# A change to a kernel

A Trainium2 kernel in raw Bass. Each change is traced through the code before it is run; then its result is given, and at the end why.

## The inputs

From the reference program:

~~~python
D_MODEL = 1024
BATCH = 1
SEQ = 256
DEPTH = 1
DEC_BATCH = 1
DEC_SEQ = 64
PAST_LEN = 256
CHUNK = 64
QBLOCK = 128
RMS_EPS = 1e-6
SSM_GROUPS = 32
SSM_GROUP_CH = 16
SSM_WIDTH = SSM_GROUPS * SSM_GROUP_CH
SSM_STATE = 64
DT_MIN = 0.001
DT_MAX = 0.1
MLA_HEADS = 8
QK_NOPE = 64
QK_ROPE = 32
QK_HEAD = QK_NOPE + QK_ROPE
V_HEAD = 64
Q_LORA = 384
KV_LORA = 256
ROPE_BASE = 10000.0
MLA_WIDTH = MLA_HEADS * V_HEAD
MEM_TOKENS = 256
MEM_HEADS = 4
MEM_HEAD = 128
MEM_WIDTH = MEM_HEADS * MEM_HEAD
N_BRANCHES = 3
IN_WIDTH = SSM_WIDTH + Q_LORA + KV_LORA + QK_ROPE + MEM_WIDTH + N_BRANCHES * D_MODEL
N_EXPERT_GROUPS = 4
EXPERTS_PER_GROUP = 8
N_EXPERTS = N_EXPERT_GROUPS * EXPERTS_PER_GROUP
TOP_K_IN_GROUP = 2
EXPERT_FF = 256
kernel_name = "hybrid_s5_mla_memxattn_hiermoe_stream_step"
~~~

The reference program's inputs, by name, type and shape:

~~~text
x_prompt: float32 [1, 256, 1024]
x_sample: float32 [1, 64, 1024]
cache_mla_ckv: float32 [1, 1, 256, 256]
cache_mla_kpe: float32 [1, 1, 256, 32]
cache_ssm_re: float32 [1, 1, 32, 64]
cache_ssm_im: float32 [1, 1, 32, 64]
cache_mem_k: float32 [1, 1, 256, 4, 128]
cache_mem_v: float32 [1, 1, 256, 4, 128]
mem_prompt: float32 [1, 256, 1024]
g_attn: float32 [1, 1024]
w_in: float32 [1, 1024, 4768]
ssm_a_re: float32 [1, 32, 64]
ssm_a_im: float32 [1, 32, 64]
ssm_log_dt: float32 [1, 32]
ssm_b_re: float32 [1, 32, 64, 16]
ssm_b_im: float32 [1, 32, 64, 16]
ssm_c_re: float32 [1, 32, 16, 64]
ssm_c_im: float32 [1, 32, 16, 64]
ssm_d: float32 [1, 512]
w_glu: float32 [1, 512, 2048]
g_qlat: float32 [1, 384]
w_uq: float32 [1, 384, 768]
g_kvlat: float32 [1, 256]
w_ukv: float32 [1, 256, 1024]
g_qn: float32 [1, 96]
g_kn: float32 [1, 96]
w_o_mla: float32 [1, 512, 1024]
g_mem: float32 [1, 1024]
w_mem_kv: float32 [1, 1024, 1024]
g_mqn: float32 [1, 128]
g_mkn: float32 [1, 128]
w_o_mem: float32 [1, 512, 1024]
w_out: float32 [1, 1024, 1024]
g_ffn: float32 [1, 1024]
w_rg: float32 [1, 1024, 4]
b_rg: float32 [1, 4]
w_re: float32 [1, 1024, 32]
b_re: float32 [1, 4, 8]
w_e1: float32 [1, 32, 1024, 256]
w_e3: float32 [1, 32, 1024, 256]
w_e2: float32 [1, 32, 256, 1024]
~~~

## The kernel

This version passes the check below. Parts that the changes do not touch are left out, as marked.

~~~python
import math
from contextlib import ExitStack
import numpy as np
import concourse.bass as bass
from concourse import mybir
F32 = mybir.dt.float32
U32 = mybir.dt.uint32
I32 = mybir.dt.int32
ALU = mybir.AluOpType
ACT = mybir.ActivationFunctionType
AX = mybir.AxisListType
D = 1024
KD = D // 128
SEQ, DEC, PAST, MEMT = 256, 64, 256, 256
TOK = SEQ + DEC
TILES = [(0, 128), (128, 128), (256, 64)]
NT = len(TILES)
G, CH, ST = 32, 16, 64
GP = G // 2
WIN, NWIN = 64, TOK // 64
H, NOPE, ROPE, QK, VH = 8, 64, 32, 96, 64
QL, KVL = 384, 256
MH, MD = 4, 128
EPS = 1e-6
SCALE_MLA = 1.0 / math.sqrt(QK)
SCALE_MEM = 1.0 / math.sqrt(MD)
NEG = -1e30
NG, EPG = 4, 8
NE, FF = NG * EPG, 256
B = 64
NJ = (TOK - 1) // B
NOV = (2 * TOK - NE) // B
NBLK = NE + NOV
FILLS = [(f, min(128, NBLK * B - f)) for f in range(NE * B, NBLK * B, 128)]
KEYS = [(0, 128), (128, 128), (256, 128), (384, 128), (512, 64)]
KEY_OF_TILE = [0, 1, 4]
# ... lines 37 to 49 left out
def constants():
    c = np.zeros((128, NCONST), np.float32)
    def put(name, value):
        a, b = CONST[name]
        c[:, a:b] = np.asarray(value, np.float32).reshape(128, b - a)
# ... lines 55 to 68 left out
    put("iotab", np.tile(np.arange(B), (128, 1)))
    put("iotablk", np.tile(np.arange(NBLK), (128, 1)))
    put("iotae", np.tile(np.arange(NE), (128, 1)))
    put("sel_b", np.stack([p // ST == 0, p // ST == 1], 1))
    even = (p // CH) % 2 == 0
    put("sel_c", np.stack([even, ~even, -1.0 * even, -1.0 * ~even], 1))
    put("valid", np.stack([p < n for _, n in TILES], 1))
# ... lines 76 to 83 stand in the diff
    SLOT_OF.extend(slots)
over_d("gateC", KD, 128, (1, 2, 0))
CHUNKS += [("ukv", 2, H * (NOPE + VH)), ("uq", 3, H * QK)]
SLOT_OF += [1, 2]
over_d("outC", 4, 128, (0, 0, 0))
# ... lines 89 to 93 left out
CHUNK_NO = {c[0]: n for n, c in enumerate(CHUNKS)}
WSLOTS, WSLOT = 3, 3072
FORMER = [max((m for m in range(n) if SLOT_OF[m] == SLOT_OF[n]), default=None) for n in range(len(CHUNKS))]
MEM_UNITS = [("mem", t, h, 2) for t in range(NT) for h in (0, 2)]
MLA_UNITS = ([("mla", 0, h, 4) for h in (0, 4)] + [("mla", 1, h, 2) for h in (0, 2, 4, 6)]
             + [("mla", 2, h, 1) for h in range(H)])
KQ_UNITS = [("k", j, half) for j in range(5) for half in (0, 1)] + [("q", t, half) for t in range(NT) for half in (0, 1)]
KQ_LAG, KQ_BUFS = 2, 4
RING = 5
def key_blocks(unit):
    kind, t = unit[0], unit[1]
# ... lines 105 to 107 left out
def attention_order(units):
    for n in range(len(units) + 2):
        if n < len(units):
            yield "S", n
        if 1 <= n <= len(units):
            yield "PT", n - 1
        if n >= 2:
# ... lines 115 to 176 stand in the diff
    return "dve" if unit[0].startswith("out") else "act"
# ... lines 178 to 188 stand in the diff
        if t < NT:
            out += [(("wout", g, t), "dve") for g in range(3)]
# ... lines 191 to 194 left out
UNITS = units_in_order()
UNIT_NO = {k: n for n, (k, _) in enumerate(UNITS)}
def last_use():
    out = {f"u{n}": ("u", 2 * n + 1) for n in range(2)}
    out |= {c: (c, NT - 1) for c in ("ql", "kv", "qm0", "qm1")}
    out |= {c: (c, 1) for c in ("mk0", "mk1", "mv0", "mv1")}
    out |= {"ukv": ("kq", 9), "uq": ("kq", len(KQ_UNITS) - 1)}
    for g, (d0, nd) in enumerate(DGROUPS):
        for br in "CB":
            out |= {f"gate{br}{g}": (f"gate{br}", d0 + nd - 1), f"out{br}{g}": (f"out{br}", d0 + nd - 1)}
# ... lines 205 to 212 stand in the diff
NORM_HEADS = {"x": 1, "m": 1, "ql": 1, "ck": 1, "qm": MH, "mk": MH, "kq": 4, "f": 1}
def norm_rows(key):
    kind, n = key
    if kind == "m" or kind == "mk":
        return 128
    if kind == "kq":
        what, j, _ = KQ_UNITS[n]
        return KEYS[j][1] if what == "k" else TILES[j][1]
    return TILES[n][1]
class Steps:
    def __init__(self, eng, own):
        self.eng, self.own, self.count = eng, own, {}
    def mark(self, ins, sem=None, by=1):
        sem = self.own if sem is None else sem
        ins.then_inc(sem, by)
        self.count[sem] = self.count.get(sem, 0) + by
        return sem, self.count[sem]
# ... lines 230 to 232 left out
def build(nc, a, o, scratch):
    ctx = ExitStack()
    with ctx:
        def sem(name):
            return ctx.enter_context(nc.semaphore(name))
        def alloc(stack, name, shape, dt=F32):
            return stack.enter_context(nc.sbuf_tensor(name, shape, dt))
# ... lines 240 to 264 left out
        pre = ExitStack()
        hT = alloc(pre, "hT", [128, KD, TOK])
        uT = alloc(pre, "uT", [128, 4, TOK])
        oTmem = alloc(pre, "oTmem", [128, 4, TOK])
        oTmla = alloc(pre, "oTmla", [128, 4, TOK])
        v = overlay(pre, [("qlat", [128, NT, QL]), ("ckv", [128, 5, KVL + ROPE])], [("gateA", [128, KD, TOK])])
        qlat, ckv, gateA = v["qlat"], v["ckv"], v["gateA"]
        gsmall = alloc(pre, "gsmall", [128, QL + KVL + 2 * QK + 2 * MD])
        s5par = alloc(pre, "s5par", [128, 5, GP])
        s5tmp = alloc(pre, "s5tmp", [128, 24, GP])
# ... lines 275 to 280 stand in the diff
        rotB = alloc(pre, "rotB", [128, 2, TOK])
        rotC = alloc(pre, "rotC", [128, 2, TOK])
        hS = alloc(pre, "hS", [128, 2, 2, TOK])
        carry = alloc(pre, "carry", [128, 2, 3, 4])
        finals = alloc(pre, "finals", [128, 2, 2, GP])
# ... lines 286 to 290 left out
        Hn, bbar, btmp, KQ, ropet, gateB, mtmp = (v[k] for k in ("Hn", "bbar", "btmp", "KQ", "ropet", "gateB", "mtmp"))
# ... lines 292 to 296 left out
        kv = [("mk", [128, 2, 2, 512]), ("mv", [128, 2, 2, 512]), ("qmem", [128, NT, MH * MD])]
        v = overlay(pre, kv + [("mem", [128, 2, D]), ("memT", [128, KD, MEMT])],
# ... lines 299 to 308 stand in the diff
        moe = ExitStack()
        ctx.enter_context(moe)
        h2 = alloc(moe, "h2", [128, NT, D])
        h2T = alloc(moe, "h2T", [128, KD, TOK])
# ... lines 313 to 341 left out
        PS = ctx.enter_context(nc.psum_tensor("PS", [128, 8, 512], F32))
        BU, YB = 5, 7
# ... lines 344 to 346 left out
        ident = const("ident")
        rope = const("rope").rearrange("p (n c d) -> p n c d", n=3, c=2)
        g_ql = gsmall[:, 0:QL]
        g_kv = gsmall[:, QL:QL + KVL]
        o1 = QL + KVL
        g_qn, g_kn = gsmall[:, o1:o1 + QK], gsmall[:, o1 + QK:o1 + 2 * QK]
        g_mq, g_mk = gsmall[:, o1 + 2 * QK:o1 + 2 * QK + MD], gsmall[:, o1 + 2 * QK + MD:]
# ... lines 354 to 367 left out
        def emptied_at(n):
            who = UNITS[n][1]
            return s["emptied_" + who], sum(1 for _, w in UNITS[:n + 1] if w == who)
        def chunk(name, kt, cols):
            return W[SLOT_OF[CHUNK_NO[name]]][:, 0:kt * cols].rearrange("p (k n) -> p k n", k=kt)
        def chunk_view(name):
            _, kt, cols = CHUNKS[CHUNK_NO[name]]
            return chunk(name, kt, cols)
        def chunk_source(name):
            w_in = a["w_in"][0].rearrange("(p k) n -> p k n", k=KD)
            w_mem = a["w_mem_kv"][0].rearrange("(p k) n -> p k n", k=KD)
            dst = chunk_view(name)
# ... lines 380 to 414 left out
        def _(sp):
            st = Steps(sp, None)
            stored = []
            def store(dst, src):
                stored.append(st.mark(sp.dma_start(dst, src), s["stored"], 16))
            def load_chunk(n):
                if FORMER[n] is not None:
                    sp.wait_ge(s["psum_full"], UNIT_NO[LAST_USE[CHUNKS[FORMER[n]][0]]] + 1)
                for dst, src in chunk_source(CHUNKS[n][0]):
                    sp.dma_start(dst, src).then_inc(chunk_loaded[SLOT_OF[n]], 16)
# ... lines 425 to 438 left out
            for n in range(2):
                sp.dma_start(mem[:, n, :], a["mem_prompt"][0][128 * n:128 * n + 128, :]).then_inc(s["mem_loaded"], 16)
# ... lines 441 to 450 left out
            for dst, name in ((g_ql, "g_qlat"), (g_kv, "g_kvlat"), (g_qn, "g_qn"), (g_kn, "g_kn"), (g_mq, "g_mqn"), (g_mk, "g_mkn")):
                sp.dma_start(dst, a[name][0].partition_broadcast(128)).then_inc(s["gains_loaded"], 16)
            for n in range(2):
                r = slice(128 * n, 128 * n + 128)
                sp.dma_start(ckv[:, 2 + n, 0:KVL], a["cache_mla_ckv"][0][0][r, :]).then_inc(s["cache_loaded"], 16)
                sp.dma_start(ckv[:, 2 + n, KVL:], a["cache_mla_kpe"][0][0][r, :]).then_inc(s["cache_loaded"], 16)
                sp.dma_start(mk[:, 1, n, :], a["cache_mem_k"][0][0][r].rearrange("t h d -> t (h d)")).then_inc(s["cache_loaded"], 16)
                sp.dma_start(mv[:, 1, n, :], a["cache_mem_v"][0][0][r].rearrange("t h d -> t (h d)")).then_inc(s["cache_loaded"], 16)
# ... lines 459 to 476 stand in the diff
                sp.dma_start(X[0:n, t, :], xp[f:f + n, :] if t < 2 else xs).then_inc(s["x_again"], 16)
            sp.wait_ge(s["h_ready"], NT)
            sp.dma_start(grow[:], a["g_ffn"][0].partition_broadcast(128)).then_inc(s["gffn_loaded"], 16)
            sp.wait_ge(s["finals_out"], 1)
# ... lines 481 to 534 left out
        def _(pe):
            mm = nc.tensor.matmul
            def begin(key):
                n = UNIT_NO[key]
                if n >= RING:
                    pe.wait_ge(*emptied_at(n - RING))
# ... lines 541 to 543 left out
            def use(name):
                sem_, value = chunk_loaded_at(name)
                pe.wait_ge(sem_, value)
                return chunk_view(name)
            def emptied(key):
                pe.wait_ge(*emptied_at(UNIT_NO[key]))
# ... lines 550 to 562 left out
            def token_major(key, w, c0, cols, lhs, f, n, kt):
                out = begin(key)
                for k in range(kt):
                    ins = mm(out[0:n, 0:cols], lhs[:, k, f:f + n], w[:, k, c0:c0 + cols], start=(k == 0), stop=(k == kt - 1))
                end(ins)
            emptied(("xT", NT - 1, 1))
            for m in range(4):
                w = use(f"u{m // 2}")
                feature_major(("u", m), w, 128 * (m % 2), hT, KD)
            pe.wait_ge(s["s5_raw_ready"], 1)
            out = begin("par")
# ... lines 574 to 583 stand in the diff
                    out = begin(("memT", t, g))
                    for k in range(4):
# ... lines 586 to 596 stand in the diff
                    src = (bpad[:, n, 4 * t:4 * t + 4].rearrange("p q g c -> p (q g c)") if n < 2
                           else cpad[:, n - 2, t].rearrange("p g s -> p (g s)"))
                    ins = nc.tensor.transpose(out[:, 128 * t:128 * t + 128], src, ident)
                end(ins)
            def s5_y(q):
                t, r = q // 4, 32 * (q % 4)
                pe.wait_ge(s["h_state"], q + 1)
                if q % 4 == 0 and t > 0:
                    pe.wait_ge(s["y_skipped"], t)
                for c in range(2):
                    ins = mm(PS[r:r + 32, YB, 0:TOK], wC[:, c, t, r:r + 32], hS[:, q % 2, c, :], start=(c == 0), stop=(c == 1))
                ins.then_inc(s["y_full"], 1)
            def s5_turn(q):
# ... lines 610 to 612 left out
                else:
                    pe.wait_ge(s["bu_free"], q)
# ... lines 615 to 619 left out
            def memory_keys(src, kt):
                if src == 0:
                    pe.wait_ge(s["mk_ready"], kt + 1)
# ... lines 623 to 628 left out
            def memory_queries(t):
                f, n = TILES[t]
                pe.wait_ge(s["qm_ready"], t + 1)
                out = begin(("qmT", t))
                for h in range(MH):
                    ins = nc.tensor.transpose(out[:, n * h:n * h + n], qmem[0:n, t, MD * h:MD * h + MD], ident[0:n, 0:n])
                end(ins)
# ... lines 636 to 642 stand in the diff
                        emptied((kind, "O", max(k for k, x in enumerate(units) if x[1] == m)))
                        for j in range(4):
                            ins = nc.tensor.transpose(out[:, n * j:n * j + n], O[0:n, m, 128 * j:128 * j + 128], ident[0:n, 0:n])
# ... lines 646 to 682 left out
            def query_latents(t):
                f, n = TILES[t]
                pe.wait_ge(s["ql_ready"], t + 1)
# ... lines 686 to 689 left out
            def key_latents(j):
# ... lines 691 to 693 left out
                else:
                    pe.wait_ge(s["ck_ready"], KEY_OF_TILE.index(j) + 1)
# ... lines 696 to 699 left out
            def latents_up(m):
                what, j, half = KQ_UNITS[m]
# ... lines 702 to 709 left out
            def heads_transposed(m):
                what, j, half = KQ_UNITS[m]
# ... lines 712 to 717 left out
            def branch(kind, d):
                g = min(d // 3, 2)
                col = 128 * (d - DGROUPS[g][0])
                if kind.startswith("gate"):
                    feature_major((kind, d), use(f"{kind}{g}"), col, hT, KD)
                else:
# ... lines 724 to 744 stand in the diff
                    w = use(f"glu{g}")
                    feature_major(("glug", d), w, 128 * (nd + d - d0), uT, 4)
                    feature_major(("gluv", d), w, 128 * (d - d0), uT, 4)
# ... lines 748 to 791 left out
            def up(slot, par, e, first, turn):
                pe.wait_ge(expert_loaded[slot], 16 * LOADS * (turn + 1))
# ... lines 794 to 847 left out
        def _(act):
            st = Steps(act, s["act_step"])
            fn = nc.scalar.activation
            junk_at = [None] * 4
            def full(key):
                act.wait_ge(s["psum_full"], UNIT_NO[key] + 1)
                return bank(key)
            def empty(dst, src, func=ACT.Copy, **kw):
                return st.mark(fn(dst, src, func, **kw), s["emptied_act"])
            def sumsq(key, srcs, *after):
                n = norm_rows(key)
                st.after(*after)
                for h, src in enumerate(srcs):
                    w = src.free_size()
                    parts = [h % 4] if w <= 256 else [0, 1, 2, 3]
                    for m in {junk_at[q] for q in parts if junk_at[q]}:
                        st.after(m)
                    q = parts[0]
                    ins = fn(junk[0:n, 256 * q:256 * q + w], src, ACT.Square, accum_out=sums[0:n, NORM_NO[key], h:h + 1])
                    m = st.mark(ins, s["sums_ready"] if h == len(srcs) - 1 else None)
                    for q in parts:
                        junk_at[q] = m
# ... lines 870 to 881 left out
            for m in range(4):
                empty(uT[:, m, :], full(("u", m))[:, 0:TOK])
            empty(s5par[:].rearrange("p n q -> p (n q)"), full("par")[:, 0:5 * GP])
            act.wait_ge(s["s5_scaled"], 1)
            fn(s5tmp[:, 2, :], s5tmp[:, 0, :], ACT.Exp).then_inc(s["s5_mag_ready"], 1)
# ... lines 887 to 915 stand in the diff
                f, n = TILES[t]
                empty(qmT[:, :, f:f + n], full(("qmT", t))[:, 0:MH * n].rearrange("p (h n) -> p h n", h=MH))
            def attention(kind, units, step, m):
                unit0, oT = (0, oTmem) if kind == "mem" else (len(MEM_UNITS), oTmla)
# ... lines 920 to 927 left out
                if step == "S":
# ... lines 929 to 931 left out
                    scale = 1.0 if kind == "mla" and t < 2 else SCALE_MEM if kind == "mem" else SCALE_MLA
# ... lines 933 to 944 left out
            def query_latents(t):
# ... lines 946 to 949 left out
            def key_latents(j):
                f, n = KEYS[j]
                empty(ckT[:, :, f:f + n], full(("ckT", j))[:, 0:2 * n].rearrange("p (k n) -> p k n", k=2))
            def latents_up(m):
                what, j, half = KQ_UNITS[m]
                src = full(("kq", m))
                dst = KQ[:, m % KQ_BUFS]
# ... lines 957 to 967 left out
            def heads_transposed(m):
                what, j, half = KQ_UNITS[m]
                f, n = KEYS[j] if what == "k" else TILES[j]
                dst = kT if what == "k" else qT
                if (what, j, half) == ("q", 0, 0):
# ... lines 973 to 980 stand in the diff
                elif kind in run:
                    run[kind](*which)
                elif kind.startswith("gate"):
                    if (kind, which[0]) == ("gateA", 0):
# ... lines 985 to 998 stand in the diff
                    act.wait_ge(*emptied_at(UNIT_NO["gluv", d - 2]))
                empty(gsig[:, d % 2, :], src[:, 0:TOK], ACT.Tanh, scale=0.5)
            for t, (f, n) in enumerate(TILES):
                act.wait_ge(*emptied_at(UNIT_NO["wout", 2, t]))
# ... lines 1003 to 1006 left out
            fn(ex4[:, 1], ex4[:, 0], ACT.Exp).then_inc(s["logits_exp"], 1)
            act.wait_ge(s["logits_in"], 2)
            fn(rs[:, 5, :], rs[:, 4, :], ACT.Exp).then_inc(s["logits_exp"], 1)
            def x_copy(par, e, first):
# ... lines 1011 to 1013 left out
                fn(xT[:, par].rearrange("p k n -> p (k n)"), PS[:, par, 0:KD * B], ACT.Copy).then_inc(s["xt_ready"], 1)
            def gate(par, e, first):
# ... lines 1016 to 1020 left out
            def y_copy(par, e, first):
# ... lines 1022 to 1024 left out
                fn(yb[:, par, 0:512], PS[0:B, 4 + 2 * par, :], ACT.Copy).then_inc(s["y_act"], 1)
# ... lines 1026 to 1040 left out
            with act.Fori(0, NOV) as i:
                with act.If(i < blocks):
                    act.wait_ge(s["ov_xt_full"], i + 1)
                    fn(xT[:, 0].rearrange("p k n -> p (k n)"), PS[:, 0, 0:KD * B], ACT.Copy).then_inc(s["ov_xt_ready"], 1)
                    act.wait_ge(s["ov_ab"], i + 1)
                    fn(tg[:, 0].rearrange("p j n -> p (j n)"), PS[:, 2, 0:2 * B], ACT.Tanh, scale=0.5).then_inc(s["ov_tanh"], 1)
# ... lines 1047 to 1049 left out
                    fn(yb[:, 0, 0:512], PS[0:B, 4, :], ACT.Copy).then_inc(s["ov_y_act"], 1)
        @block.vector
        def _(dve):
            st = Steps(dve, s["dve_step"])
            V_ = nc.vector
            def full(key):
                dve.wait_ge(s["psum_full"], UNIT_NO[key] + 1)
                return bank(key)
            def link(ins, sem_=None):
                st.after(st.mark(ins, sem_))
            def norm(key):
                dve.wait_ge(s["rstd_ready"], NORM_NO[key] + 1)
                return rstd[0:norm_rows(key), NORM_NO[key], 0:NORM_HEADS[key[0]]]
            def scaled_rows(dst, src, r, gain, ready):
                V_.scalar_tensor_tensor(dst, src, r, gain, ALU.mult, ALU.mult).then_inc(ready, 1)
            def scaled_heads(rows_, key, heads, gain, ready):
                n = norm_rows(key)
                r = norm(key)
                for h in range(heads):
                    ins = V_.scalar_tensor_tensor(rows_[:, h, :], rows_[:, h, :], r[:, h:h + 1], gain[0:n], ALU.mult, ALU.mult)
                    if h < heads - 1:
                        st.mark(ins)
                return ins
# ... lines 1073 to 1075 left out
            gmem = memT[:, 0:4, :].rearrange("p k n -> p (k n)")
            dve.wait_ge(s["mem_loaded"], 16 * 3)
            for t in range(2):
                scaled_rows(mem[:, t, :], mem[:, t, :], norm(("m", t)), gmem, s["mem_ready"])
# ... lines 1080 to 1094 stand in the diff
                cb = cosT[:, q, None, :].broadcast_to([128, NWIN, WIN])
                sb_ = sinT[:, q, None, :].broadcast_to([128, NWIN, WIN])
# ... lines 1097 to 1103 left out
                m4 = st.mark(V_.tensor_tensor(win(rotB[:, 1]), win(re), sb_, ALU.mult), s["bu_free"])
# ... lines 1105 to 1127 left out
                dst = hS[:, q % 2]
# ... lines 1129 to 1139 left out
                st.mark(V_.tensor_copy(finals[:, :, :, q].rearrange("p s c -> p c s"), dst[:, :, SEQ - 1:TOK:DEC]), s["finals_copied"])
                if q % 4 == 0 and q > 0:
                    y_skip(q // 4 - 1)
            def y_skip(t):
                dve.wait_ge(s["y_full"], 4 * t + 4)
                V_.scalar_tensor_tensor(uT[:, t, :], uT[:, t, :], dskip[:, t:t + 1], PS[:, YB, 0:TOK], ALU.mult, ALU.add)\
                    .then_inc(s["y_skipped"], 1)
            dve.wait_ge(s["params_loaded"], 16 * 7)
            def attention(kind, units, step, m):
                if step not in ("S", "O"):
                    return
                unit0 = 0 if kind == "mem" else len(MEM_UNITS)
                _, t, h0, nh = units[m]
                n = TILES[t][1]
                nk = sum(key_blocks(units[m]))
                w = soft[0:n, (unit0 + m) % 4]
                if step == "S":
                    src = full((kind, "S", m))[0:n, 0:nh * nk]
                    heads = src.rearrange("p (h k) -> p h k", h=nh)
                    if kind == "mla" and t < 2:
                        mask = const(f"mask{t}")[0:n, None, :].broadcast_to([n, nh, nk])
                        link(V_.scalar_tensor_tensor(heads, heads, SCALE_MLA, mask, ALU.mult, ALU.add))
                        V_.tensor_reduce(w[:, 0, 0:nh], heads, AX.X, ALU.max, negate=True).then_inc(s["scores_max"], 1)
                    else:
                        link(V_.tensor_reduce(w[:, 0, 0:nh], heads, AX.X, ALU.max, negate=True))
                        V_.tensor_scalar(w[:, 0, 0:nh], w[:, 0, 0:nh], SCALE_MEM if kind == "mem" else SCALE_MLA, None, ALU.mult)\
                            .then_inc(s["scores_max"], 1)
                else:
                    dv = MD if kind == "mem" else VH
                    src = full((kind, "O", m))[0:n, 0:nh * dv].rearrange("p (h d) -> p h d", h=nh)
                    link(V_.reciprocal(w[:, 2, 0:nh], w[:, 1, 0:nh]))
                    st.mark(V_.tensor_tensor(O[0:n, t, dv * h0:dv * (h0 + nh)].rearrange("p (h d) -> p h d", h=nh), src,
                                             w[:, 2, 0:nh, None].broadcast_to([n, nh, dv]), ALU.mult), s["emptied_dve"])
            def heads_up(m):
                what, j, half = KQ_UNITS[m]
# ... lines 1175 to 1186 left out
            def gated(kind, d):
                src = full((kind, d))[:, 0:TOK]
                if kind == "outC":
                    dve.wait_ge(*emptied_at(UNIT_NO["gateC", d]))
                    link(V_.scalar_tensor_tensor(mergedT[:, d, :], mergedT[:, d, :], 1.0, src, ALU.add, ALU.mult), s["emptied_dve"])
                else:
                    dve.wait_ge(*emptied_at(UNIT_NO["gateB", d]))
# ... lines 1194 to 1217 stand in the diff
                m = mtmp[:, d % 2, :]
                link(V_.scalar_tensor_tensor(m, gsig[:, d % 2, :], 1.0, src, ALU.add, ALU.mult), s["emptied_dve"])
                if d == 0:
                    dve.wait_ge(*emptied_at(UNIT_NO["gateA", KD - 1]))
# ... lines 1222 to 1343 left out
            def y_copy(par, e, first):
# ... lines 1345 to 1347 left out
                V_.tensor_copy(yb[:, par, 512:], PS[0:B, 5 + 2 * par, :]).then_inc(s["y_dve"], 1)
# ... lines 1349 to 1359 left out
            with dve.Fori(0, NOV) as i:
                with dve.If(i < blocks):
# ... lines 1362 to 1366 left out
                    V_.tensor_copy(yb[:, 0, 512:], PS[0:B, 5, :]).then_inc(s["ov_y_dve"], 1)
# ... lines 1368 to 1373 left out
        def _(pool):
            st = Steps(pool, s["pool_step"])
            g_ = nc.gpsimd
            def link(ins, sem_=None):
                st.after(st.mark(ins, sem_))
            def norms(first, last):
                for n in range(first, last):
                    key = NORMS[n]
                    rows_, heads = norm_rows(key), NORM_HEADS[key[0]]
                    pool.wait_ge(s["sums_ready"], n + 1)
                    link(g_.tensor_scalar(means[0:rows_, n, 0:heads], sums[0:rows_, n, 0:heads], 1.0 / NORM_WIDTH[key[0]], EPS, ALU.mult, ALU.add))
# ... lines 1385 to 1391 stand in the diff
            tt, ts = g_.tensor_tensor, g_.tensor_scalar
            link(tt(tmp[0], are, dt, ALU.mult), s["s5_scaled"])
            link(tt(tmp[1], aim, dt, ALU.mult))
            two_pi = 2 * math.pi
# ... lines 1396 to 1427 left out
            pool.wait_ge(s["psum_full"], UNIT_NO["xT", NT - 1, 1] + 1)
# ... lines 1429 to 1435 left out
                st.mark(ts(bpad[:, c, :, 0, :], bbar[:, c], const("sel_b")[:, 0:1], None, ALU.mult))
                st.mark(ts(bpad[:, c, :, 1, :], bbar[:, c], const("sel_b")[:, 1:2], None, ALU.mult), s["s5_padded"])
# ... lines 1438 to 1443 stand in the diff
            n = 1
            while n < WIN:
                t1 = flat[:, 0:GP * n].rearrange("p (q j) -> p q j", q=GP)
                t2 = flat[:, 512:512 + GP * n].rearrange("p (q j) -> p q j", q=GP)
# ... lines 1448 to 1452 left out
                st.mark(tt(t1, s0, cn, ALU.mult))
                link(tt(t2, c0, sn, ALU.mult))
# ... lines 1455 to 1461 stand in the diff
                if e >= 2:
                    pool.wait_ge(s["xt_full"], e - 1)
# ... lines 1464 to 1508 left out
~~~

## The check

Each version is built for the chip and then run in the instruction-level simulator with its race detector on. The run must end, and the outputs must be finite and agree with the reference within bounds. A version can fail by a data race, a semaphore race, a deadlock, NaN or inf, wrong values, a read of memory that it has not written, or a refusal by the build. The simulator fills memory that was never written with NaN and refuses most reads of bytes that still belong to an earlier tile. The race detector takes semaphore waits and drains, with what follows from them, as order. Queue order serves between TensorE's matmuls and transposes, except in the row-tile case below; on another engine it does not order a compute instruction's write after an earlier compute instruction's read, whatever the distance. It also counts as data races, when nothing orders them, two engines on one PSUM bank and 32-partition quadrant, reads included; two matmuls from different row tiles of one tiling mode into one bank and quadrant; and two Pool instructions in which different Q7 cores both read or both write the same 16 partitions, the cores being counted from each operand's start partition. A wait on an engine's compute instruction covers its earlier compute instructions. Most reads of SBUF or PSUM bytes last written under another tensor's name are refused, padding included.

## Change 1, to the kernel above

~~~diff
--- before.py
+++ after.py
@@ -76,8 +76,8 @@
     put("tokid", np.stack([np.where(p < n, p + f, 0) for f, n in TILES], 1))
     put("half", np.full((128, 8), -0.5))
     return c
-CHUNKS = [("u0", KD, 256), ("u1", KD, 256), ("ql", KD, QL), ("kv", KD, KVL + ROPE), ("qm0", KD, 256),
-          ("qm1", KD, 256), ("mk0", KD, 256), ("mk1", KD, 256), ("mv0", KD, 256), ("mv1", KD, 256)]
+CHUNKS = [("u0", KD, 256), ("u1", KD, 256), ("qm0", KD, 256), ("qm1", KD, 256), ("mk0", KD, 256),
+          ("mk1", KD, 256), ("mv0", KD, 256), ("mv1", KD, 256), ("ql", KD, QL), ("kv", KD, KVL + ROPE)]
 SLOT_OF = [n % 3 for n in range(len(CHUNKS))]
 def over_d(name, kt, per_tile, slots):
     CHUNKS.extend((f"{name}{g}", kt, per_tile * nd) for g, (d0, nd) in enumerate(DGROUPS))
@@ -115,62 +115,96 @@
             yield "O", n - 2
             if n - 1 == len(units) or units[n - 1][1] != units[n - 2][1]:
                 yield "OT", units[n - 2][1]
+PACE = 19.0
+def cost(step):
+    return {"qm0": 3.4, "qm1": 3.4, "mk0": 3.4, "mk1": 3.4, "mv0": 3.4, "mv1": 3.4, "ql": 5.1, "kv": 3.8, "gateC": 4.3,
+            "gateB": 4.3, "gateA": 4.3, "outC": 2.1, "outB": 2.1, "kq": 2.2, "mem": 2.2, "mla": 2.0}.get(step[0], 0.5)
 def middle():
-    out, fills, turns = [], [], iter(range(GP))
-    beats = 0
-    def beat():
-        nonlocal beats
-        if beats % S5_EVERY == 0:
-            out.extend(("turn", q) for q in [next(turns, None)] if q is not None)
-        beats += 1
+    out, fills, later = [], [], []
+    spent, turn = 0.0, 0
+    def put(*step):
+        nonlocal spent, turn
+        out.append(step)
+        spent += cost(step)
+        if later:
+            out.append(later.pop(0))
+        if started and turn < GP and spent >= turn * PACE:
+            out.append(("turn", turn))
+            if turn % 4 == 0 and turn > 0:
+                gelu_of(turn // 4 - 1)
+            turn += 1
+    def gelu_of(t):
+        later.extend((stage, t) for stage in ("z0", "z1", "z2", "z3"))
     def fill(n=1):
         for _ in range(n):
             if fills:
-                out.append(fills.pop(0))
-    def attention(kind, units, order_fill):
+                put(*fills.pop(0))
+    def attention(kind, units, each):
         for step, m in attention_order(units):
-            out.append((kind, step, m))
+            put(kind, step, m)
             if step == "S":
-                beat()
-                fill(order_fill)
-    fills = [("gateC", d) for d in range(KD)]
-    for src in range(2):
+                fill(each)
+    started = False
+    for name in ("qm0", "qm1"):
+        for t in range(NT):
+            put(name, t)
+    for name in ("mk0", "mk1"):
+        for t in range(2):
+            put(name, t)
+    for n in range(4):
+        put("s5T", n)
+    for t in range(NT):
+        put("norm_qm", t)
+    started, spent = True, 0.0
+    for name in ("mv0", "mv1"):
+        for t in range(2):
+            put(name, t)
+        for t in range(2) if name == "mv0" else ():
+            put("norm_mk", t)
+    fills = [("ql", t) for t in range(NT)] + [("kv", t) for t in range(NT)] + [("gateC", d) for d in range(KD)]
+    for t in range(NT):
+        put("qmT", t)
+    for src in (1, 0):
         for kt in range(2):
-            out.append(("mkT", src, kt))
-            beat()
+            put("mkT", src, kt)
+            fill()
+    attention("mem", MEM_UNITS, 2)
     for t in range(NT):
-        out.append(("qmT", t))
-        beat()
-        if t < 2:
-            fill()
-    attention("mem", MEM_UNITS, 1)
+        put("norm_ql", t)
+        put("norm_ck", t)
     fill(KD)
     fills = [("outC", d) for d in range(KD)]
     for t in range(NT):
-        out.append(("qlT", t))
-        beat()
+        put("qlT", t)
     for j in range(len(KEYS)):
-        out.append(("ckT", j))
-        beat()
+        put("ckT", j)
     for n in range(len(KQ_UNITS) + KQ_LAG):
         if n < len(KQ_UNITS):
-            out.append(("kq", n))
+            put("kq", n)
         if n % 2 == 1:
             fill()
         if n >= KQ_LAG:
-            out.append(("kqT", n - KQ_LAG))
-        beat()
+            put("kqT", n - KQ_LAG)
     fill(KD)
     fills = [("gateB", d) for d in range(KD)] + [("gateA", d) for d in range(KD)]
     attention("mla", MLA_UNITS, 1)
+    while turn < GP:
+        put("turn", turn)
+        if turn % 4 == 0:
+            gelu_of(turn // 4 - 1)
+        turn += 1
+        fill(1)
+    put("last_y")
+    gelu_of(3)
+    fill(1)
+    put("finals")
     fill(KD)
     for d in range(KD):
-        out.append(("outB", d))
-        beat()
-    out.extend(("turn", q) for q in turns)
+        put("outB", d)
+    out.extend(later)
     return out
-S5_EVERY = 4
 MIDDLE = middle()
+NOT_UNITS = ("turn", "norm_qm", "norm_mk", "norm_ql", "norm_ck", "z0", "z1", "z2", "z3", "last_y", "finals")
 def emptier(unit):
     if unit[0] in ("mem", "mla"):
         return {"S": "act", "PT": "act", "O": "dve", "OT": "act"}[unit[1]]
@@ -178,11 +212,8 @@
 def units_in_order():
     out = [(("xT", t, g), "act") for t in range(NT) for g in range(2)]
     out += [(("u", m), "act") for m in range(4)] + [("par", "act")]
-    out += [((c, t), "act") for c in ("ql", "kv", "qm0", "qm1") for t in range(NT)]
     out += [(("memT", t, g), "act") for t in range(2) for g in range(2)]
-    out += [((c, t), "act") for c in ("mk0", "mk1", "mv0", "mv1") for t in range(2)]
-    out += [(("s5T", n), "act") for n in range(4)]
-    out += [(step, emptier(step)) for step in MIDDLE if step[0] != "turn"]
+    out += [(step, emptier(step)) for step in MIDDLE if step[0] not in NOT_UNITS]
     for d in range(KD):
         out += [(("glug", d), "act"), (("gluv", d), "dve")]
     for t in range(NT + 1):
@@ -205,8 +236,8 @@
         out |= {f"glu{g}": ("gluv", d0 + nd - 1), f"gateA{g}": ("gateA", d0 + nd - 1), f"wout{g}": ("wout", g, NT - 1)}
     return out
 LAST_USE = last_use()
-NORMS = ([("x", t) for t in range(NT)] + [("m", t) for t in range(2)] + [("ql", t) for t in range(NT)]
-         + [("ck", t) for t in range(NT)] + [("qm", t) for t in range(NT)] + [("mk", t) for t in range(2)]
+NORMS = ([("x", t) for t in range(NT)] + [("m", t) for t in range(2)] + [("qm", t) for t in range(NT)]
+         + [("mk", t) for t in range(2)] + [("ql", t) for t in range(NT)] + [("ck", t) for t in range(NT)]
          + [("kq", n) for n in range(len(KQ_UNITS))] + [("f", t) for t in range(NT)])
 NORM_NO = {k: n for n, k in enumerate(NORMS)}
 NORM_WIDTH = {"x": D, "m": D, "ql": QL, "ck": KVL, "qm": MD, "mk": MD, "kq": QK, "f": D}
@@ -275,6 +306,7 @@
         cosT = alloc(pre, "cosT", [128, GP, WIN])
         sinT = alloc(pre, "sinT", [128, GP, WIN])
         wB = alloc(pre, "wB", [128, 2, 4, 128])
+        gelu = alloc(pre, "gelu", [128, 2, TOK])
         wC = alloc(pre, "wC", [128, 2, 4, 128])
         dskip = alloc(pre, "dskip", [128, 4])
         rotA = alloc(pre, "rotA", [128, 2, TOK])
@@ -299,10 +331,10 @@
                     kv + [("mkT", [128, 2, MH, MEMT]), ("qmT", [128, MH, TOK])],
                     [("ckT", [128, 2, 576]), ("qlT", [128, 3, TOK]), ("V", [128, 5, 512]),
                      ("kT", [128, H, 576])],
-                    [("gelu", [128, 4, TOK]), ("finrow", [GP, 4, 128]), ("gsig", [128, 2, TOK])])
+                    [("finrow", [GP, 4, 128]), ("gsig", [128, 2, TOK])])
         mem, memT, mk, mv, qmem, mkT, qmT = (v[k] for k in ("mem", "memT", "mk", "mv", "qmem", "mkT", "qmT"))
         ckT, qlT, V, kT = (v[k] for k in ("ckT", "qlT", "V", "kT"))
-        gelu, finrow, gsig = (v[k] for k in ("gelu", "finrow", "gsig"))
+        finrow, gsig = v["finrow"], v["gsig"]
         mergedT = alloc(pre, "mergedT", [128, KD, TOK])
         W = [alloc(pre, f"W{i}", [128, WSLOT]) for i in range(WSLOTS)]
         pre.close()
@@ -459,18 +491,21 @@
             sp.wait_ge(s["x0_loaded"], 16)
             for f, n in FILLS:
                 sp.dma_start(scratch["y"][f:f + n, :], X0[0:n, 0, :]).then_inc(s["y_filled"], 16)
-            for n in range(3, CHUNK_NO["mv1"] + 1):
+            for n in range(3, CHUNK_NO["kv"] + 1):
+                load_chunk(n)
+            for t in range(2):
+                sp.wait_ge(s["mk_ready"], t + 1)
+                sp.wait_ge(*emptied_at(UNIT_NO["mv1", t]))
+                store(o["mem_k"][128 * t:128 * t + 128, :], mk[:, 0, t, :])
+                store(o["mem_v"][128 * t:128 * t + 128, :], mv[:, 0, t, :])
+            for n in range(CHUNK_NO["gateC0"], CHUNK_NO["gateC2"] + 1):
                 load_chunk(n)
             for t, (f, n) in enumerate(TILES):
                 sp.wait_ge(s["ck_ready"], t + 1)
                 j = KEY_OF_TILE[t]
                 store(o["ckv_p"][f:f + n, :] if t < 2 else o["ckv_s"], ckv[0:n, j, 0:KVL])
                 store(o["kpe_p"][f:f + n, :] if t < 2 else o["kpe_s"], ckv[0:n, j, KVL:])
-            for t in range(2):
-                sp.wait_ge(s["mk_ready"], t + 1)
-                store(o["mem_k"][128 * t:128 * t + 128, :], mk[:, 0, t, :])
-                store(o["mem_v"][128 * t:128 * t + 128, :], mv[:, 0, t, :])
-            for n in range(CHUNK_NO["gateC0"], CHUNK_NO["glu0"]):
+            for n in range(CHUNK_NO["ukv"], CHUNK_NO["glu0"]):
                 load_chunk(n)
             sp.wait_ge(s["psum_full"], UNIT_NO["mla", "S", len(MLA_UNITS) - 1] + 1)
             for t, (f, n) in enumerate(TILES):
@@ -574,10 +609,6 @@
             for n in range(5):
                 ins = nc.tensor.transpose(out[:, GP * n:GP * n + GP], s5raw[:, n, :], ident[0:GP, 0:GP])
             end(ins)
-            for name in ("ql", "kv", "qm0", "qm1"):
-                w = use(name)
-                for t, (f, n) in enumerate(TILES):
-                    token_major((name, t), w, 0, CHUNKS[CHUNK_NO[name]][2], hT, f, n, KD)
             for t in range(2):
                 pe.wait_ge(s["mem_ready"], t + 1)
                 for g in range(2):
@@ -586,11 +617,10 @@
                         ins = nc.tensor.transpose(out[:, 128 * k:128 * k + 128], mem[:, t, 4 * g + k::KD], ident)
                     end(ins)
             emptied(("memT", 1, 1))
-            for name in ("mk0", "mk1", "mv0", "mv1"):
-                w = use(name)
-                for t in range(2):
-                    token_major((name, t), w, 0, 256, memT, 128 * t, 128, KD)
-            for n in range(4):
+            def projection(name, t):
+                f, n = TILES[t] if name[0] != "m" else (128 * t, 128)
+                token_major((name, t), use(name), 0, CHUNKS[CHUNK_NO[name]][2], memT if name[0] == "m" else hT, f, n, KD)
+            def s5_operand(n):
                 pe.wait_ge(s["s5_padded"], n + 1)
                 out = begin(("s5T", n))
                 for t in range(4):
@@ -636,7 +666,7 @@
             def attention(kind, units, step, m):
                     mem_ = kind == "mem"
                     if (step, m) == ("S", 0):
-                        emptied(("qmT", NT - 1) if mem_ else ("kqT", len(KQ_UNITS) - 1))
+                        emptied(("mkT", 0, 1) if mem_ else ("kqT", len(KQ_UNITS) - 1))
                     out = begin((kind, step, m))
                     if step == "OT":
                         n = TILES[m][1]
@@ -724,21 +754,25 @@
                     if d == 0:
                         emptied(("mem" if kind == "outC" else "mla", "OT", NT - 1))
                     feature_major((kind, d), use(f"{kind}{g}"), col, oTmem if kind == "outC" else oTmla, 4)
+            def last_states():
+                pe.wait_ge(s["finals_copied"], GP)
+                pe.wait_ge(s["bu_free"], GP)
+                for n in range(4):
+                    ins = nc.tensor.transpose(PS[0:GP, BU, 128 * n:128 * n + 128], finals[:, n // 2, n % 2, :], ident)
+                ins.then_inc(s["finals_full"], 1)
             run = {"turn": s5_turn, "mkT": memory_keys, "qmT": memory_queries, "qlT": query_latents, "ckT": key_latents,
-                   "kq": latents_up, "kqT": heads_transposed}
+                   "kq": latents_up, "kqT": heads_transposed, "s5T": s5_operand, "finals": last_states}
             for kind, *which in MIDDLE:
                 if kind in ("mem", "mla"):
                     attention(kind, MEM_UNITS if kind == "mem" else MLA_UNITS, *which)
                 elif kind in run:
                     run[kind](*which)
-                else:
+                elif kind.startswith(("gate", "out")):
                     branch(kind, *which)
-            s5_y(GP - 1)
-            pe.wait_ge(s["finals_copied"], GP)
-            pe.wait_ge(s["bu_free"], GP)
-            for n in range(4):
-                ins = nc.tensor.transpose(PS[0:GP, BU, 128 * n:128 * n + 128], finals[:, n // 2, n % 2, :], ident)
-            ins.then_inc(s["finals_full"], 1)
+                elif kind in CHUNK_NO:
+                    projection(kind, *which)
+                elif kind == "last_y":
+                    s5_y(GP - 1)
             pe.wait_ge(s["z_ready"], 4)
             for g, (d0, nd) in enumerate(DGROUPS):
                 for d in range(d0, d0 + nd):
@@ -887,29 +921,31 @@
             act.wait_ge(s["s5_reduced"], 1)
             fn(s5tmp[:, 5, :], s5tmp[:, 4, :], ACT.Sin).then_inc(s["s5_sin_ready"], 1)
             fn(s5tmp[:, 6, :], s5tmp[:, 4, :], ACT.Sin, scale=0.5).then_inc(s["s5_sin_ready"], 1)
-            copied = [empty(qlat[0:n, t, :], full(("ql", t))[0:n, 0:QL]) for t, (f, n) in enumerate(TILES)]
-            for t, (f, n) in enumerate(TILES):
-                sumsq(("ql", t), [qlat[0:n, t, :]], copied[t])
-            copied = [empty(ckv[0:n, KEY_OF_TILE[t], :], full(("kv", t))[0:n, 0:KVL + ROPE]) for t, (f, n) in enumerate(TILES)]
-            for t, (f, n) in enumerate(TILES):
-                sumsq(("ck", t), [ckv[0:n, KEY_OF_TILE[t], 0:KVL]], copied[t])
-            for c in range(2):
-                copied = [empty(qmem[0:n, t, 256 * c:256 * c + 256], full((f"qm{c}", t))[0:n, 0:256]) for t, (f, n) in enumerate(TILES)]
-            for t, (f, n) in enumerate(TILES):
-                sumsq(("qm", t), [qmem[0:n, t, MD * h:MD * h + MD] for h in range(MH)], copied[t])
             act.wait_ge(s["mem_ready"], 2)
             for t in range(2):
                 for g in range(2):
                     empty(memT[:, 4 * g:4 * g + 4, 128 * t:128 * t + 128],
                           full(("memT", t, g)).rearrange("p (k n) -> p k n", k=4))
-            for name, dst in (("mk", mk), ("mv", mv)):
-                for c in range(2):
-                    copied = [empty(dst[:, 0, t, 256 * c:256 * c + 256], full((f"{name}{c}", t))[:, 0:256]) for t in range(2)]
-            for t in range(2):
-                sumsq(("mk", t), [mk[:, 0, t, MD * h:MD * h + MD] for h in range(MH)], copied[t])
-            for n in range(4):
-                dst = wB[:, n] if n < 2 else wC[:, n - 2]
-                empty(dst.rearrange("p t s -> p (t s)"), full(("s5T", n)))
+            def projection(name, t):
+                what, c = name[0:2], int(name[2:] or 0)
+                src = full((name, t))
+                if what in ("mk", "mv"):
+                    m = empty((mk if what == "mk" else mv)[:, 0, t, 256 * c:256 * c + 256], src[:, 0:256])
+                    if name == "mk1":
+                        sumsq(("mk", t), [mk[:, 0, t, MD * h:MD * h + MD] for h in range(MH)], m)
+                    return
+                n = TILES[t][1]
+                if what == "ql":
+                    sumsq(("ql", t), [qlat[0:n, t, :]], empty(qlat[0:n, t, :], src[0:n, 0:QL]))
+                elif what == "kv":
+                    dst = ckv[0:n, KEY_OF_TILE[t], :]
+                    sumsq(("ck", t), [dst[:, 0:KVL]], empty(dst, src[0:n, 0:KVL + ROPE]))
+                else:
+                    m = empty(qmem[0:n, t, 256 * c:256 * c + 256], src[0:n, 0:256])
+                    if c == 1:
+                        sumsq(("qm", t), [qmem[0:n, t, MD * h:MD * h + MD] for h in range(MH)], m)
+            def s5_operand(n):
+                empty((wB[:, n] if n < 2 else wC[:, n - 2]).rearrange("p t s -> p (t s)"), full(("s5T", n)))
             def memory_keys(src, kt):
                 empty(mkT[:, src, :, 128 * kt:128 * kt + 128], full(("mkT", src, kt)).rearrange("p (h n) -> p h n", h=MH))
             def memory_queries(t):
@@ -973,8 +1009,19 @@
                     act.wait_ge(s["y_filled"], 16 * len(FILLS))
                 empty(dst[0:QK, 4 * half:4 * half + 4, f:f + n],
                       full(("kqT", m))[0:QK, 0:4 * n].rearrange("p (h n) -> p h n", h=4))
-            run = {"mkT": memory_keys, "qmT": memory_queries, "qlT": query_latents, "ckT": key_latents,
-                   "kq": latents_up, "kqT": heads_transposed}
+            def last_states():
+                act.wait_ge(s["finals_full"], 1)
+                st.mark(fn(finrow[:].rearrange("q n p -> q (n p)"), PS[0:GP, BU, :], ACT.Copy), s["finals_out"])
+            def y_squared(t):
+                act.wait_ge(s["y_skipped"], t + 1)
+                if t >= 2:
+                    act.wait_ge(s["z_ready"], t - 1)
+                fn(gelu[:, t % 2, :], uT[:, t, :], ACT.Square).then_inc(s["y_square"], 1)
+            def y_tanh(t):
+                act.wait_ge(s["y_inner"], t + 1)
+                fn(gelu[:, t % 2, :], gelu[:, t % 2, :], ACT.Tanh, scale=math.sqrt(2 / math.pi)).then_inc(s["y_tanh"], 1)
+            run = {"mkT": memory_keys, "qmT": memory_queries, "qlT": query_latents, "ckT": key_latents, "kq": latents_up,
+                   "kqT": heads_transposed, "s5T": s5_operand, "finals": last_states, "z0": y_squared, "z2": y_tanh}
             for kind, *which in MIDDLE:
                 if kind in ("mem", "mla"):
                     attention(kind, MEM_UNITS if kind == "mem" else MLA_UNITS, *which)
@@ -985,14 +1032,8 @@
                         act.wait_ge(s["stored"], 16 * 10)
                     dst = {"A": gateA, "B": gateB, "C": mergedT}[kind[-1]]
                     empty(dst[:, which[0], :], full((kind, which[0]))[:, 0:TOK], ACT.Tanh, scale=0.5)
-            act.wait_ge(s["finals_full"], 1)
-            st.mark(fn(finrow[:].rearrange("q n p -> q (n p)"), PS[0:GP, BU, :], ACT.Copy), s["finals_out"])
-            for t in range(4):
-                act.wait_ge(s["y_skipped"], t + 1)
-                fn(gelu[:, t, :], uT[:, t, :], ACT.Square).then_inc(s["y_square"], 1)
-            for t in range(4):
-                act.wait_ge(s["y_inner"], t + 1)
-                fn(gelu[:, t, :], gelu[:, t, :], ACT.Tanh, scale=math.sqrt(2 / math.pi)).then_inc(s["y_tanh"], 1)
+                elif kind in CHUNK_NO:
+                    projection(kind, *which)
             for d in range(KD):
                 src = full(("glug", d))
                 if d >= 2:
@@ -1080,15 +1121,17 @@
             dve.wait_ge(s["s5_den"], 1)
             V_.reciprocal(s5tmp[:, 11, :], s5tmp[:, 10, :]).then_inc(s["s5_rden"], 1)
             dve.wait_ge(s["gains_loaded"], 16 * 6)
-            for t, (f, n) in enumerate(TILES):
-                scaled_rows(qlat[0:n, t, :], qlat[0:n, t, :], norm(("ql", t)), g_ql[0:n], s["ql_ready"])
-            for t, (f, n) in enumerate(TILES):
-                c = ckv[0:n, KEY_OF_TILE[t], 0:KVL]
-                scaled_rows(c, c, norm(("ck", t)), g_kv[0:n], s["ck_ready"])
-            for t, (f, n) in enumerate(TILES):
-                scaled_heads(qmem[0:n, t].rearrange("p (h d) -> p h d", h=MH), ("qm", t), MH, g_mq, None).then_inc(s["qm_ready"], 1)
-            for t in range(2):
-                scaled_heads(mk[:, 0, t].rearrange("p (h d) -> p h d", h=MH), ("mk", t), MH, g_mk, None).then_inc(s["mk_ready"], 1)
+            def normalised(kind, t):
+                n = norm_rows((kind, t))
+                if kind == "ql":
+                    scaled_rows(qlat[0:n, t, :], qlat[0:n, t, :], norm(("ql", t)), g_ql[0:n], s["ql_ready"])
+                elif kind == "ck":
+                    c = ckv[0:n, KEY_OF_TILE[t], 0:KVL]
+                    scaled_rows(c, c, norm(("ck", t)), g_kv[0:n], s["ck_ready"])
+                elif kind == "qm":
+                    scaled_heads(qmem[0:n, t].rearrange("p (h d) -> p h d", h=MH), ("qm", t), MH, g_mq, None).then_inc(s["qm_ready"], 1)
+                else:
+                    scaled_heads(mk[:, 0, t].rearrange("p (h d) -> p h d", h=MH), ("mk", t), MH, g_mk, None).then_inc(s["mk_ready"], 1)
             def s5_turn(q):
                 def win(x):
                     return x.rearrange("p (w j) -> p w j", j=WIN)
@@ -1194,24 +1237,31 @@
                     m = mtmp[:, d % 2, :]
                     link(V_.scalar_tensor_tensor(m, gateB[:, d, :], 1.0, src, ALU.add, ALU.mult), s["emptied_dve"])
                     st.mark(V_.tensor_tensor(mergedT[:, d, :], mergedT[:, d, :], m, ALU.add))
+            def gelu_inner(t):
+                dve.wait_ge(s["y_square"], t + 1)
+                link(V_.tensor_scalar(gelu[:, t % 2, :], gelu[:, t % 2, :], 0.044715, 1.0, ALU.mult, ALU.add))
+                V_.tensor_tensor(gelu[:, t % 2, :], gelu[:, t % 2, :], uT[:, t, :], ALU.mult).then_inc(s["y_inner"], 1)
+            def gelu_outer(t):
+                dve.wait_ge(s["y_tanh"], t + 1)
+                link(V_.tensor_scalar(gelu[:, t % 2, :], gelu[:, t % 2, :], 0.5, 0.5, ALU.mult, ALU.add))
+                V_.tensor_tensor(uT[:, t, :], gelu[:, t % 2, :], uT[:, t, :], ALU.mult).then_inc(s["z_ready"], 1)
             for kind, *which in MIDDLE:
                 if kind in ("mem", "mla"):
                     attention(kind, MEM_UNITS if kind == "mem" else MLA_UNITS, *which)
+                elif kind.startswith("norm_"):
+                    normalised(kind[5:], *which)
+                elif kind == "z1":
+                    gelu_inner(*which)
+                elif kind == "z3":
+                    gelu_outer(*which)
+                elif kind == "last_y":
+                    y_skip(3)
                 elif kind == "turn":
                     s5_turn(*which)
                 elif kind == "kq":
                     heads_up(*which)
                 elif kind.startswith("out"):
                     gated(kind, *which)
-            y_skip(3)
-            for t in range(4):
-                dve.wait_ge(s["y_square"], t + 1)
-                link(V_.tensor_scalar(gelu[:, t, :], gelu[:, t, :], 0.044715, 1.0, ALU.mult, ALU.add))
-                V_.tensor_tensor(gelu[:, t, :], gelu[:, t, :], uT[:, t, :], ALU.mult).then_inc(s["y_inner"], 1)
-            for t in range(4):
-                dve.wait_ge(s["y_tanh"], t + 1)
-                link(V_.tensor_scalar(gelu[:, t, :], gelu[:, t, :], 0.5, 0.5, ALU.mult, ALU.add))
-                V_.tensor_tensor(uT[:, t, :], gelu[:, t, :], uT[:, t, :], ALU.mult).then_inc(s["z_ready"], 1)
             for d in range(KD):
                 src = full(("gluv", d))[:, 0:TOK]
                 dve.wait_ge(*emptied_at(UNIT_NO["glug", d]))
@@ -1385,7 +1435,7 @@
                     g_.tensor_tensor(rstd[0:rows_, n, 0:heads], means[0:rows_, n, 0:heads], const("half")[0:rows_, 0:heads], ALU.pow)\
                         .then_inc(s["rstd_ready"], 1)
             pool.wait_ge(s["const_loaded"], 16)
-            norms(0, NORM_NO["ql", 0])
+            norms(0, NORM_NO["qm", 0])
             are, aim, dt = s5par[:, 0, :], s5par[:, 1, :], s5par[:, 4, :]
             tmp = [s5tmp[:, n, :] for n in range(24)]
             pool.wait_ge(*emptied_at(UNIT_NO["par"]))
@@ -1438,6 +1488,7 @@
             for c in range(2):
                 st.mark(ts(cpad[:, c, :, 0, :], craw[:, c], const("sel_c")[:, 2 * c:2 * c + 1], None, ALU.mult))
                 st.mark(ts(cpad[:, c, :, 1, :], craw[:, c], const("sel_c")[:, 2 * c + 1:2 * c + 2], None, ALU.mult), s["s5_padded"])
+            norms(NORM_NO["qm", 0], NORM_NO["mk", 0])
             st.mark(g_.tensor_copy(cosT[:, :, 0], tmp[7]))
             link(g_.tensor_copy(sinT[:, :, 0], tmp[5]))
             flat = btmp[:].rearrange("p n q c -> p (n q c)")
@@ -1455,7 +1506,7 @@
                 link(tt(sinT[:, :, n:2 * n], t1, t2, ALU.add))
                 n *= 2
             link(ts(tmp[8], sinT[:, :, WIN - 1], -1.0, None, ALU.mult), s["s5_tables"])
-            norms(NORM_NO["ql", 0], len(NORMS))
+            norms(NORM_NO["mk", 0], len(NORMS))
             pool.wait_ge(s["h2_stored"], 16 * NT)
             pool.wait_ge(s["idx_ready"], 1)
             for e in range(NE + 1):
~~~

### Trace

1. The hunks in order.
 - CHUNKS: the same ten chunks, with ql and kv last; W slots shift.
 - `middle()`: one list now holds projections, s5T, norms, turns, GELU stages z0 to z3, last_y and finals.
 - UNITS: projections and s5T leave the prefix, memT moves ahead of them, NOT_UNITS filters the rest.
 - NORMS: qm, mk, ql, ck.
 - SBUF: `gelu` is its own [128, 2, TOK]; the last overlay view keeps finrow and gsig.
 - SP: memory stores first, then gateC loads, ckv stores, the rest.
 - PE: projection, s5_operand, last_states; the wait of the first mem S.
 - ACT: the same steps plus y_squared and y_tanh.
 - DVE: normalised, gelu_inner, gelu_outer.
 - Pool: norms split in three.

2. Slots. u0 0, u1 1, qm0 2, qm1 0, mk0 1, mk1 2, mv0 0, mv1 1, ql 2, kv 0, then gateC 1, 2, 0. Widest is ql: 8*384 = 3072 = WSLOT. `load_chunk` waits `psum_full` for the former's last use: ql waits ("mk1", 1), kv waits ("mv0", 1), gateC0 ("mv1", 1), gateC1 ("ql", 2), gateC2 ("kv", 2). These names exist in UNIT_NO. Each former use comes earlier on PE than the new chunk's first use. The preload of chunks 0 to 2 is in left-out lines.

3. Can SP close a cycle? It loads through kv, then waits `mk_ready` and `emptied_at(UNIT_NO["mv1", t])`, then loads gateC. PE must reach mv1 and DVE must reach norm_mk without gateC. MIDDLE puts qmT and mkT after them. The fills list is ql x3, kv x3, gateC x8; the four mkT steps take ql0, ql1, ql2, kv0. The first gateC comes inside mem attention. No cycle. SP then waits `ck_ready` before ukv. Six mem units take twelve fills and only ten remain, so gateC is finished there; norm_ck follows and ukv is first needed at kq. It closes too.

4. Unit order per engine. PE: xT, u, par, memT, MIDDLE. ACT: xT, u, par, memT, MIDDLE. UNITS has that order. In the PE dispatch "qm0", "ql", "kv" are CHUNK_NO keys, while "outC" and "gateC" match the earlier branch. On ACT "gate" matches before CHUNK_NO, and "turn", "norm_*", "last_y", z1, z3 match nothing. DVE takes mem, mla, norm_*, z1, z3, last_y, turn, kq, out*. `emptier` gives "act" for projections and s5T, and ACT empties them. The cumulative counts agree, so no ring wait is early or unreachable.

5. `int(name[2:] or 0)` gives 0 for ql and kv. `started` is bound before the first `put`, so the closure finds it. `for t in range(2) if name == "mv0" else ()` parses as a conditional iterable.

6. Norm order. `sums_ready` is waited as n + 1 in NORMS order. ACT makes sums at qm1 (t 0..2), at mk1 (0..1), then ql 0..2, kv 0..2, then kq. NORMS has qm, mk, ql, ck, kq. For qm the sum reads 512 columns; the wait on the qm1 copy covers the earlier qm0 copy of that engine. Pool runs x and m, the S5 parameters and padding, then qm, the tables, then mk onward.
 Is there a cycle at Pool's qm norms? They need ACT at ("qm1", t), ahead of which ACT needs `mem_ready`, given by DVE from the m norms in the first batch, and the s5 steps, which Pool drives before padding ends. PE's s5T waits `s5_padded`, issued before `norms(NORM_NO["qm", 0], NORM_NO["mk", 0])`. DVE reaches norm_qm after its reciprocal. No cycle.

7. First turn. `started` is set, spent = 0, so turn 0 follows ("mv0", 0). DVE turn 0 may wait for the tables; Pool makes them after the qm norms and before the mk norms. The later norm_mk needs the mk sums, which ACT gives before mv0. Closed. The wait of PE's turn on wB/wC lies in left-out lines 610-612; s5T still comes before turn 0.

8. Overlaid bytes. mkT lies over mem and qmT over memT in the second view (after 22528 bytes of mk, mv, qmem). memT's last readers are the mv1 matmuls. ACT writes qmT only after `full(("qmT", t))`, issued by PE after mv1, and TensorE's matmuls complete in program order by the Trainium skill's TensorE page. mem's readers, the memT transposes, are earlier still. mem attention waits `emptied(("mkT", 0, 1))`: with src in (1, 0) that is the last mkT, and it also covers qmT. Had qmT stayed the key, mkT would have been uncovered; the hunk changed both.

9. ckT, qlT and V lie over mk and mv, which DMAs store. The protecting wait is not printed. The printed total for `stored`, 16 * 10 at gateA, still holds: 4 memory stores plus 6 ckv stores. Any unseen wait that previously covered the memory stores, which were then the last four, had to ask for all ten, and all ten still precede qlT without a cycle: ck_ready comes from norm_ck, before qlT. The DMA page of the Trainium skill warns that partial counts prove little; the full count is safe.

10. Are the mv stores safe against ACT's writes? The mv1 wait covers mv0 of the same t, since `emptied_act` is counted on ACT in order. mk is covered by `mk_ready`, which follows the last scaled head.

11. Turn placement. Spent: mv and norm_mk about 14.6, qmT and mkT 3.5, fills 61.1, mem 21 * 2.2 = 46.2, norms 3, qlT and ckT 4, kq phase 60, mla 45 * 2 = 90 and 14 gates 60.2; about 342. Turn 15 needs 285, so all sixteen turns lie before the end of mla and the while loop does nothing. `gelu_of(0..2)` fires at turns 4, 8, 12. MLA uses 14 of 16 gate fills; one goes after last_y, one after finals. After last_y, `later` holds four stages; the remaining gates, finals and eight outB steps pop them all.

12. GELU for t = 0. The y_skip of DVE turn 4 waits `y_full` 4, which is s5_y(3). z0 on ACT waits `y_skipped` 1 and writes gelu[:, 0]; z1 on DVE waits `y_square` 1, its two instructions joined by `link`; z2 waits `y_inner` 1; z3 waits `y_tanh` 1 and writes uT[:, 0]. Each wait of z0 to z3 names an earlier MIDDLE item.
 Does anything still read uT[:, 0] as S5 input? Turns 0 to 3 do, by `q // 4`; their matmuls come before s5_y(3) on PE, so `y_full` 4 covers them. Turn 4 uses row 1.
 t = 2 reuses buffer 0: `if t >= 2: act.wait_ge(s["z_ready"], t - 1)` asks for 1, the z3 of t = 0, its last reader. t = 3 asks for 2, the z3 of t = 1. Closed. PE's GLU waits `z_ready` 4.

13. z3 overwrites uT while ACT's Square and z1 had read it: the chain y_square, y_inner, y_tanh completes both before z3. The wait also meets the same-engine write-after-read rule on DVE.

14. finals. `bu_free` GP and `finals_copied` GP come from turn 15; PE writes bank 5, ACT reads it after `finals_full`. Ring units use banks 0 to 4 and YB is 7, so there is no collision. finrow lies at bytes 0 to 2048 of the overlay and gsig at 2048 to 4608, both in ckT (4608 bytes). ckT's readers are kq matmuls, finished before finals_full. finrow and gsig do not overlap, so SP's store is undisturbed by gsig.

15. Last slices: s5_y(15) at last_y on PE, y_skip(3) on DVE at the same entry, z0 of t = 3 after it. Bank 7 is not written by the ring.

16. Space. The new gelu adds 2 * 320 * 4 = 2560 bytes; the shrunken view (was 9728) was never the largest (the mem view is 38912). The total cannot be formed, since lines 240-264 are left out. The addition also shifts tensors from wC on relative to the MoE allocations, whose loads are in left-out lines; that stays a residual risk.

17. Weighing. No printed line gives a cycle, an uncovered access or a wrong count. The riskiest new access is the interleaved write of uT and reuse of gelu[:, t % 2], closed by `y_full` 4t + 4 and `act.wait_ge(s["z_ready"], t - 1)`. What remains is unseen space and the shifted MoE overlay. The forecast is a pass.

Verdict before the run: it passes the check (chance of passing: 72 in 100).

### Result

The version passed the check.

## Why change 1 passed

A near version deadlocked:

~~~text
DeadlockException: Deadlock detected!
simulate(): machine quiescent with 23 timeline(s) still parked — deadlock:
  core 0 I-106: parked on SemWait { wait: SyncWait { sync_type: semaphore, id: 142, ant_name: Some("ck_ready"), wait_mode: sem_ge_imm, wait_value: Some(1), wait_reg: None }, receive_overhead_ns: 0 }
  core 0 I-2656: parked on SemWait { wait: SyncWait { sync_type: semaphore, id: 113, ant_name: Some("psum_full"), wait_mode: sem_ge_imm, wait_value: Some(38), wait_reg: None }, receive_overhead_ns: 8 }
[cut]
~~~

From that version to this one:

~~~diff
--- before.py
+++ after.py
@@ -492,5 +492,12 @@
             for f, n in FILLS:
                 sp.dma_start(scratch["y"][f:f + n, :], X0[0:n, 0, :]).then_inc(s["y_filled"], 16)
-            for n in range(3, CHUNK_NO["mv1"] + 1):
+            for n in range(3, CHUNK_NO["kv"] + 1):
+                load_chunk(n)
+            for t in range(2):
+                sp.wait_ge(s["mk_ready"], t + 1)
+                sp.wait_ge(*emptied_at(UNIT_NO["mv1", t]))
+                store(o["mem_k"][128 * t:128 * t + 128, :], mk[:, 0, t, :])
+                store(o["mem_v"][128 * t:128 * t + 128, :], mv[:, 0, t, :])
+            for n in range(CHUNK_NO["gateC0"], CHUNK_NO["gateC2"] + 1):
                 load_chunk(n)
             for t, (f, n) in enumerate(TILES):
@@ -499,9 +506,5 @@
                 store(o["ckv_p"][f:f + n, :] if t < 2 else o["ckv_s"], ckv[0:n, j, 0:KVL])
                 store(o["kpe_p"][f:f + n, :] if t < 2 else o["kpe_s"], ckv[0:n, j, KVL:])
-            for t in range(2):
-                sp.wait_ge(s["mk_ready"], t + 1)
-                store(o["mem_k"][128 * t:128 * t + 128, :], mk[:, 0, t, :])
-                store(o["mem_v"][128 * t:128 * t + 128, :], mv[:, 0, t, :])
-            for n in range(CHUNK_NO["gateC0"], CHUNK_NO["glu0"]):
+            for n in range(CHUNK_NO["ukv"], CHUNK_NO["glu0"]):
                 load_chunk(n)
             sp.wait_ge(s["psum_full"], UNIT_NO["mla", "S", len(MLA_UNITS) - 1] + 1)
@@ -664,5 +667,5 @@
                     mem_ = kind == "mem"
                     if (step, m) == ("S", 0):
-                        emptied(("qmT", NT - 1) if mem_ else ("kqT", len(KQ_UNITS) - 1))
+                        emptied(("mkT", 0, 1) if mem_ else ("kqT", len(KQ_UNITS) - 1))
                     out = begin((kind, step, m))
                     if step == "OT":
~~~

The easiest break was the load order on SP. `CHUNKS` now puts ql and kv after mv1, while `ck_ready` is reached only after the kv projection, its sums and `norm_ck`. The line `for n in range(3, CHUNK_NO["kv"] + 1):` loads both before SP waits on anything that they produce. The gateC chunks then load before the `ck_ready` wait, because their units come between the kv projections and `norm_ck`. The memory stores ahead of them wait only on `mk_ready` and the mv1 copies, which need neither ql, kv nor gateC.

The near version stopped its first range at mv1, waited `ck_ready`, and later loaded from gateC0. No printed range there loaded ql or kv. Counting units gives 6 xT, 4 u, 1 par, 4 memT, 6 qm, 4 mk, 4 s5T, 4 mv, 3 qmT and one mkT, so ("ql", 0) is number 37 and its `psum_full` wait is 38. I-2656 is parked on 38 and I-106 on `ck_ready` 1, likely SP. The printed part of the message shows no PE wait, and the rest is cut; by the code, PE stands at `use("ql")`.

The deciding rule comes from the code: an in-order queue must issue a load before it waits on that load's result.

On a chip. No chip run of this version is shown, and a pass in the simulator leaves that open.

The trace in hindsight. The forecast was right. Step 3 decided it, with step 2's slot chain: SP loads through kv first, and gateC comes before `norm_ck`. The pass settles that doubt for this build and step 16's space doubt.

Step 8 overreaches: "mkT would have been uncovered". The first mem S is unit 44, so `begin` waits for unit 39, ("ql", 1); that covers both mkT blocks of src 1 (units 36 and 38). Only those of src 0, units 40 and 42, would lack that ring wait. A run of this alone: not run.

The other counts hold: 342.6 spent against 285, 14 of 16 gate fills, ten stores. Step 9 rested on an unprinted wait, step 14 on the left-out bank mapping and kq lines, step 12 on the left-out place of `s5_y`, and step 16 on unseen allocations.

To carry over. When a change reorders a list of weight chunks, recheck every load range that is bounded by a chunk's name: each chunk must still be loaded, and before the loading queue waits on any result computed from it.
